# A change to a kernel

A Trainium2 kernel in Tile for eight cores. Each change is traced through the code before it is run; then its result is given, and at the end why.

## The inputs

From the reference program:

~~~python
D_MODEL = 2048
BATCH = 1
SEQ = 256
DEPTH = 2
N_META = 16
BLOCK = 128
META_PAD = BLOCK - N_META
SB_HEADS = 8
SB_HEAD_DIM = 128
SB_W = SB_HEADS * SB_HEAD_DIM
MLA_HEADS = 8
Q_LORA = 512
KV_LORA = 256
NOPE_DIM = 128
ROPE_DIM = 64
V_DIM = 128
MLA_W = MLA_HEADS * V_DIM
ROPE_THETA = 10000.0
D_FF = 5632
CONV_W = 3
EPS = 1e-6
IN_WIDTHS = (SB_W, SB_W, SB_W, Q_LORA, KV_LORA, ROPE_DIM, D_MODEL, D_MODEL)
D_IN = SB_W * 3 + Q_LORA + KV_LORA + ROPE_DIM + 2 * D_MODEL
kernel_name = "hybrid_stickbreak_mla_convglu"
_drawn_inputs = setup_float32
def setup_float32(seed: int = 0) -> dict:
    key = jax.random.key(0)
    ks = jax.random.split(key, 20)
    f32 = jnp.float32
    def nrm(k, shape, scale):
        return jax.random.normal(k, shape, f32) * scale
    def gain(k, shape):
        return 1.0 + 0.02 * jax.random.normal(k, shape, f32)
    return {
        "x": nrm(ks[0], (BATCH, SEQ, D_MODEL), 1.0),
        "meta_tokens": nrm(ks[1], (N_META, D_MODEL), 1.0),
        "norm_mix": gain(ks[2], (DEPTH, D_MODEL)),
        "w_in": nrm(ks[3], (DEPTH, D_MODEL, D_IN), D_MODEL ** -0.5),
        "q_norm": gain(ks[4], (DEPTH, Q_LORA)),
        "w_uq": nrm(ks[5], (DEPTH, Q_LORA, MLA_HEADS * (NOPE_DIM + ROPE_DIM)), Q_LORA ** -0.5),
        "kv_norm": gain(ks[6], (DEPTH, KV_LORA)),
        "w_ukv": nrm(ks[7], (DEPTH, KV_LORA, MLA_HEADS * (NOPE_DIM + V_DIM)), KV_LORA ** -0.5),
        "w_sb_out": nrm(ks[8], (DEPTH, SB_W, D_MODEL), SB_W ** -0.5),
        "w_mla_out": nrm(ks[9], (DEPTH, MLA_W, D_MODEL), MLA_W ** -0.5),
        "w_o": nrm(ks[10], (DEPTH, D_MODEL, D_MODEL), D_MODEL ** -0.5),
        "norm_ffn": gain(ks[11], (DEPTH, D_MODEL)),
        "w_up": nrm(ks[12], (DEPTH, D_MODEL, 2 * D_FF), D_MODEL ** -0.5),
        "conv_w": nrm(ks[13], (DEPTH, CONV_W, 2 * D_FF), CONV_W ** -0.5),
        "conv_b": nrm(ks[14], (DEPTH, 2 * D_FF), 0.02),
        "w_down": nrm(ks[15], (DEPTH, D_FF, D_MODEL), D_FF ** -0.5),
        "final_norm": gain(ks[16], (D_MODEL,)),
    }
def setup_float32(seed=0):
    import zlib
    import numpy as np
    out = dict(_drawn_inputs(seed))
    spreads = {}
    factors = {'norm_mix': 4.095,
     'q_norm': 8.0,
     'kv_norm': 8.0,
     'norm_ffn': 2.799,
     'conv_b': 2.814,
     'final_norm': 2.895}
    for name, (base, spread) in spreads.items():
        noise = np.random.default_rng([zlib.crc32(name.encode()), seed]).standard_normal(out[name].shape)
        drawn = base * np.exp(spread * noise) if base else spread * noise
        out[name] = __import__('jax').numpy.asarray(drawn.astype(out[name].dtype))
    for name, factor in factors.items():
        out[name] = (out[name] * factor).astype(out[name].dtype)
    return out
def setup_inputs():
    return {k: jnp.asarray(v).astype(jnp.bfloat16) for k, v in setup_float32(0).items()}
~~~

## The kernel

This version passes the check below.

~~~python
import numpy as np
import ml_dtypes
import concourse.bass as bass
from concourse import mybir
BF = mybir.dt.bfloat16
HF = mybir.dt.float16
F32 = mybir.dt.float32
ACT = mybir.ActivationFunctionType
ALU = mybir.AluOpType
AX = mybir.AxisListType
A8 = ("core_a", "core_b", "hbm")
G8 = [list(range(8))]
EPS = 1e-6
T = 272
META = 16
TT = [(0, 16), (16, 144), (144, 272)]
CHUNKS = [(0, 144), (144, 272)]
FF = 704
NEG = -1e30
def input_shard_spec():
    return {
        "norm_ffn": (None, A8),
        "final_norm": (A8,),
        "w_uq": (None, None, A8),
        "w_ukv": (None, None, A8),
        "w_sb_out": (None, None, A8),
        "w_mla_out": (None, None, A8),
        "w_o": (None, None, A8),
        "w_down": (None, None, A8),
    }
def _consts():
    bf = ml_dtypes.bfloat16
    k = np.arange(128)
    ident = np.eye(128)
    perm = np.zeros((128, 128))
    for m in range(64):
        perm[m, m] = 1
    for m in range(64, 96):
        perm[m - 32, m] = 1
    for m in range(96, 128):
        perm[m - 96, m] = 1
    dup = (k[:, None] % 64 == k[None, :] % 64).astype(float)
    ntri = -(k[:, None] >= k[None, :]).astype(float)
    negsb = np.where(k[:, None] < k[None, :], 0.0, NEG)
    negml = np.where(k[None, :] <= k[:, None], 0.0, NEG)
    cb = np.concatenate([ident, perm, dup, ntri, negsb, negml], axis=1).astype(bf)
    half = 32
    freqs = (10000.0 ** (-np.arange(half, dtype=np.float32) / half)).astype(np.float32)
    ang = np.arange(T, dtype=np.float32)[:, None] * freqs[None, :]
    c, s = np.cos(ang).T, np.sin(ang).T
    tb = np.concatenate([c, c, -s, s], axis=0).astype(np.float32)
    return cb, tb
def kernel(tc, ins, outs):
    nc = tc.nc
    V, S, PE, GP, SP = nc.vector, nc.scalar, nc.tensor, nc.gpsimd, nc.sync
    out = outs[0]
    pid = SP.partition_id()
    cb_np, tb_np = _consts()
    cb_d = nc.inline_tensor(cb_np, name="cbtab")
    tb_d = nc.inline_tensor(tb_np, name="tbtab")
    par = np.arange(16)[:, None] % 2
    sel_d = nc.inline_tensor(np.concatenate([np.repeat(par == 0, 128, 1), np.repeat(par == 1, 128, 1)], 1).astype(np.float32), name="seltab")
    S.preload_act_table_set("natural_log_exp_and_others")
    from contextlib import ExitStack
    with ExitStack() as es:
        cp = es.enter_context(tc.sbuf_pool(name="cst", bufs=1))
        wp = es.enter_context(tc.sbuf_pool(name="wts", bufs=1))
        ap1 = es.enter_context(tc.sbuf_pool(name="act1", bufs=1))
        wk = es.enter_context(tc.sbuf_pool(name="work", bufs=2))
        pm = es.enter_context(tc.psum_pool(name="pm", bufs=5))
        pz = es.enter_context(tc.psum_pool(name="pz", bufs=3))
        def psum(name, dt=F32, pool=None):
            return (pool or pm).tile([128, 512] if dt == F32 else [128, 1024], dt, name=name, tag="z" if pool is pz else "b")
        SYNC = mybir.DependencyInfo(mybir.DependencyClass.Sync, mybir.DependencyReason.DATA)
        DEPTH = 3
        hist = []
        hold = []
        def ld(out_, in_):
            d = SP.dma_start(out=out_, in_=in_)
            if hold:
                tc.add_manual_dep(d.ins, hold.pop().ins.name, SYNC, reason="load behind an exchange")
            if len(hist) >= DEPTH:
                tc.add_manual_dep(d.ins, hist[-DEPTH].ins.name, SYNC, reason="load depth")
            hist.append(d)
            if small:
                small.pop(0)()
            return d
        small = []
        def tmpf(name, n):
            return wk.tile([128, n], F32, name=name, tag="tf", bufs=7)
        def tmpb(name, n, p=128):
            return wk.tile([p, n], HF, name=name, tag="tbf", bufs=12)
        W = [dict(), dict()]
        cb = cp.tile([128, 768], BF, name="cb")
        S.dma_start(out=cb[:, 0:128], in_=cb_d[:, 0:128])
        gm = cp.tile([16, 128], BF, name="gm")
        SP.dma_start(out=gm[:], in_=ins["norm_mix"][0].rearrange("(a p) -> a p", p=128))
        gl = cp.tile([32, 128], BF, name="gl")
        V.memset(gl[:], 1.0)
        xtok = []
        def load_x(i):
            ts, te = TT[i]
            t_ = wp.tile([128, 8, 256], BF, name=f"xtok{i}", tag=f"wd{i}")
            v_ = t_[0:te - ts].rearrange("p a b -> p (a b)")
            SP.dma_start(out=v_, in_=ins["meta_tokens"][:, :] if i == 0 else ins["x"][0, ts - META:te - META, :])
            xtok.append(v_)
        load_x(0)
        load_x(1)
        def load_gl():
            for l in range(2):
                SP.dma_start(out=gl[16 + 2 * l:18 + 2 * l, :], in_=ins["norm_mix"][l, bass.ds(pid * 256, 256)].rearrange("(a p) -> a p", p=128))
                S.dma_start(out=gl[20 + 2 * l:22 + 2 * l, :], in_=ins["norm_ffn"][l].rearrange("(a p) -> a p", p=128))
                SP.dma_start(out=gl[26 + l:27 + l, 0:64], in_=ins["q_norm"][l:l + 1, bass.ds(pid * 64, 64)])
                SP.dma_start(out=gl[26 + l:27 + l, 64:96], in_=ins["kv_norm"][l:l + 1, bass.ds(pid * 32, 32)])
        S.dma_start(out=cb[:, 128:768], in_=cb_d[:, 128:768])
        S.dma_start(out=gl[24:26, :], in_=ins["final_norm"][:].rearrange("(a p) -> a p", p=128))
        ident, perm, dup, ntri, negsb, negml = [cb[:, 128 * i:128 * i + 128] for i in range(6)]
        cf = cp.tile([128, 256], F32, name="cf")
        V.tensor_copy(out=cf[:], in_=cb[:, 256:512])
        dupf, ntrif = cf[:, 0:128], cf[:, 128:256]
        idh = cp.tile([128, 128], HF, name="idh")
        V.tensor_copy(out=idh[:], in_=ident)
        tb = cp.tile([128, T], F32, name="tb")
        S.dma_start(out=tb[:], in_=tb_d[:, :])
        nonesf = cp.tile([128, 128], F32, name="nonesf")
        V.memset(nonesf[:], -1.0)
        sel2 = cp.tile([128, 2], BF, name="sel2")
        V.memset(sel2[:], 0.0)
        V.memset(sel2[0:64, 0:1], 1.0 / 512)
        V.memset(sel2[64:96, 1:2], 1.0 / 256)
        nones = cp.tile([128, 128], BF, name="nones")
        V.memset(nones[:], -1.0)
        o2048 = cp.tile([128, 128], BF, name="o2048")
        V.memset(o2048[:], 1.0 / 2048)
        onesf = cp.tile([128, 128], F32, name="onesf")
        V.memset(onesf[:], 1.0)
        epst = cp.tile([128, 1], F32, name="epst")
        V.memset(epst[:], EPS)
        sel16 = cp.tile([16, 2, 128], F32, name="sel16")
        S.dma_start(out=sel16[:].rearrange("p a b -> p (a b)"), in_=sel_d[:, :])
        pgm = psum("pgm", BF)
        PE.transpose(pgm[:, 0:16], gm[:], ident[0:16, 0:16])
        gmix = cp.tile([128, 16], F32, name="gmix")
        V.tensor_copy(out=gmix[:], in_=pgm[:, 0:16])
        gall = cp.tile([128, 32], F32, name="gall")
        def trans_gl():
            pgl = psum("pgl", BF)
            PE.transpose(pgl[:, 0:32], gl[:], ident[0:32, 0:32])
            V.tensor_copy(out=gall[:], in_=pgl[:, 0:32])
        def load_c(l):
            src = ins["w_in"][l].rearrange("(k p) c -> p k c", p=128)
            wc = wp.tile([128, 16, 104], BF, name=f"wc{l}", tag="wc")
            ld(wc[:, :, 0:64], src[:, :, bass.ds(pid * 64 + 3072, 64)])
            ld(wc[:, :, 64:96], src[:, :, bass.ds(pid * 32 + 3584, 32)])
            ld(wc[:, :, 96:104], src[:, :, bass.ds(pid * 8 + 3840, 8)])
            W[l]["c"] = wc
        def load_qkv(l):
            src = ins["w_in"][l].rearrange("(k p) c -> p k c", p=128)
            for i, n in enumerate("qkv"):
                w = wp.tile([128, 16, 128], BF, name=f"w{n}{l}", tag=f"w{n}")
                for hf in range(2):
                    ld(w[:, 8 * hf:8 * hf + 8], src[:, 8 * hf:8 * hf + 8, bass.ds(pid * 128 + 1024 * i, 128)])
                W[l][n] = w
        def load_gate(l):
            src = ins["w_in"][l].rearrange("(k p) c -> p k c", p=128)
            for i in range(2):
                w = wp.tile([128, 16, 256], BF, name=f"wg{i}{l}", tag=f"wg{i}")
                for hf in range(2):
                    ld(w[:, 8 * hf:8 * hf + 8], src[:, 8 * hf:8 * hf + 8, bass.ds(pid * 256 + 3904 + 2048 * i, 256)])
                W[l][f"g{i}"] = w
        def load_lora(l):
            uq = wp.tile([128, 4, 256], BF, name=f"uq{l}", tag="uq")
            ukv = wp.tile([128, 2, 256], BF, name=f"ukv{l}", tag="ukv")
            wu = ins["w_uq"][l].rearrange("(q a) c -> q a c", a=4)
            ld(uq[:, :, 0:192], wu)
            SP.dma_start(out=uq[:, :, 192:224], in_=wu[:, :, 160:192])
            SP.dma_start(out=uq[:, :, 224:256], in_=wu[:, :, 128:160])
            ld(ukv[:], ins["w_ukv"][l].rearrange("(q a) c -> q a c", a=2))
            W[l]["uq"], W[l]["ukv"] = uq, ukv
        def load_br(l):
            for n, key in (("sb", "w_sb_out"), ("ml", "w_mla_out")):
                w = wp.tile([128, 8, 256], BF, name=f"w{n}{l}", tag=f"w{n}")
                ld(w[:], ins[key][l].rearrange("(k p) c -> p k c", p=128))
                W[l][n] = w
        def load_wo(l):
            w = wp.tile([128, 16, 256], BF, name=f"wo{l}", tag="wo")
            src = ins["w_o"][l].rearrange("(k p) c -> p k c", p=128)
            for hf in range(2):
                ld(w[:, 8 * hf:8 * hf + 8], src[:, 8 * hf:8 * hf + 8])
            W[l]["o"] = w
        def up_off(jj):
            return 640 if jj == 10 else (jj % 2) * 768 + 128 * (jj // 2)
        def cwi(jj, t):
            i = 40 + t if jj == 10 else 20 * (jj % 2) + 5 * t + jj // 2
            return slice(i, i + 1)
        SEG = ((0, 704, 0), (704, 64, 5632 + 640), (768, 640, 5632))
        def load_cw(l):
            cw4 = wk.tile([44, 128], BF, name=f"cw4{l}", tag="cw4", bufs=2)
            def put(dst, src):
                small.append(lambda: SP.dma_start(out=dst, in_=src))
            for o, b in ((0, 0), (20, 5632)):
                put(cw4[o:o + 15, :], ins["conv_w"][l][:, bass.ds(pid * FF + b, 640)].rearrange("t (j f) -> t j f", f=128))
                put(cw4[o + 15:o + 20, :], ins["conv_b"][l, bass.ds(pid * FF + b, 640)].rearrange("(j f) -> j f", f=128))
            for o, b in ((0, 640), (64, 5632 + 640)):
                put(cw4[40:43, o:o + 64], ins["conv_w"][l][:, bass.ds(pid * FF + b, 64)])
                put(cw4[43:44, o:o + 64], ins["conv_b"][l:l + 1, bass.ds(pid * FF + b, 64)])
            W[l]["cw4"] = cw4
        def trans_cw(l):
            pc = psum(f"pcw{l}", BF)
            PE.transpose(pc[:, 0:44], W[l]["cw4"][:], ident[0:44, 0:44])
            cw = wk.tile([128, 44], F32, name=f"cw{l}", tag="cw", bufs=1)
            V.tensor_copy(out=cw[:, 0:20], in_=pc[:, 0:20])
            V.tensor_scalar(cw[:, 20:40], pc[:, 20:40], 0.5, None, ALU.mult)
            V.tensor_copy(out=cw[0:64, 40:44], in_=pc[0:64, 40:44])
            V.tensor_scalar(cw[64:128, 40:44], pc[64:128, 40:44], 0.5, None, ALU.mult)
            W[l]["cw"] = cw
        def load_up(l):
            ups = []
            src = ins["w_up"][l].rearrange("(k p) c -> p k c", p=128)
            for q in range(4):
                w = wp.tile([128, 4, 2 * FF], BF, name=f"wup{q}{l}", tag=f"wup{q}")
                for o, n_, b in SEG:
                    ld(w[:, :, o:o + n_], src[:, 4 * q:4 * q + 4, bass.ds(pid * FF + b, n_)])
                ups.append(w)
            W[l]["up"] = ups
        def load_down(l):
            dn = []
            src = ins["w_down"][l].rearrange("(r f) c -> f r c", r=8)
            for j in range(5):
                w = wp.tile([128, 8, 256], BF, name=f"wd{j}{l}", tag=f"wd{j}")
                ld(w[:], src[128 * j:128 * j + 128])
                dn.append(w)
            w = wp.tile([128, 4, 256], BF, name=f"wd5{l}", tag="wd5")
            ld(w[:], ins["w_down"][l].rearrange("(r f) c -> r f c", r=8)[:, 640:704].rearrange("r (p a) c -> r p a c", a=4))
            dn.append(w)
            W[l]["dn"] = dn
        h = ap1.tile([128, 2, T], F32, name="hres")
        xu = ap1.tile([128, 11, T + 2], HF, name="xu")
        V.memset(xu[:, :, 0:2], 0.0)
        NC = [ce - cs for cs, ce in CHUNKS]
        hgt = [ap1.tile([128, 16 * NC[c] + 16], HF, name=f"hg{c}", tag=f"hg{c}") for c in range(2)]
        sst = [ap1.tile([128, NC[c]], F32, name=f"ss{c}", tag=f"ss{c}") for c in range(2)]
        for s_ in sst:
            V.memset(s_[:], 0.0)
        def hgv(c, n):
            return hgt[c][:, 0:16 * n].rearrange("p (r a t) -> p r a t", r=8, a=2)
        ext = [ap1.tile([128, 32 * NC[c]], HF, name=f"ex{c}", tag=f"ex{c}") for c in range(2)]
        u4t = [ap1.tile([128, 12 * NC[c]], HF, name=f"u4{c}", tag=f"u4{c}") for c in range(2)]
        def exv(t, c, o, r, n):
            return t[c][:, o * n:(o + r) * n].rearrange("p (r t) -> p r t", r=r)
        def osb(c, n):
            return exv(ext, c, 0, 8, n)
        def oml(c, n):
            return exv(ext, c, 8, 8, n)
        def mrg(c, n):
            return ext[c][:, 16 * n:32 * n].rearrange("p (r a t) -> p r a t", r=8, a=2)
        def ub(c, j, n):
            return exv(ext, c, 8 * j, 8, n) if j < 4 else exv(u4t, c, 8 * (j - 4), 8 if j == 4 else 4, n)
        finbuf = [hgt[c][:, 0:8 * 258].rearrange("p (r f) -> p r f", r=8) for c in range(2)]
        cqb = [ap1.tile([128, 2, 4, NC[c]], HF, name=f"cq{c}") for c in range(2)]
        ckb = [ap1.tile([128, 2, 2, NC[c]], HF, name=f"ck{c}") for c in range(2)]
        krb = [ap1.tile([64, 2, NC[c]], HF, name=f"kr{c}") for c in range(2)]
        cst = [ap1.tile([16, NC[c]], F32, name=f"cst{c}") for c in range(2)]
        shared = [t[:] for t in hgt + sst + ext + u4t + cqb + ckb + krb + cst]
        def send_h(c, gi, cs, ce):
            n = ce - cs
            hg = wk.tile([128, 2, n], HF, name="hgs", tag="hgs")
            for a in range(2):
                V.tensor_scalar(hg[:, a, :], h[:, a, cs:ce], gall[:, 16 + 2 * gi + a:17 + 2 * gi + a], None, ALU.mult)
            bcast(hgv(c, n), hg[:], "R p a t -> S p R a t")
            sq = wk.tile([128, 2, n], BF, name="sqs", tag="sqs")
            S.activation(sq[:], h[:, :, cs:ce], ACT.Square)
            return sq
        def send_ss(c, sq):
            n = sq.shape[2]
            ps = psum("pssq")
            for a in range(2):
                PE.matmul(ps[:, 0:n], lhsT=o2048[:], rhs=sq[:, a, :], start=a == 0, stop=a == 1)
            row = wk.tile([1, n], F32, name="ssrow", tag="ssrow", bufs=1)
            S.copy(row[:], ps[0:1, 0:n])
            bcast(sst[c][0:8, 0:n], row[:], "R p t -> S (R p) t")
        def rstd_from(ps, n, tag):
            ln = tmpf("lnt", n)
            S.activation(ln[:], ps, ACT.Ln, bias=epst[:])
            rs = wk.tile([128, n], F32, name=f"rs{tag}", tag=f"rs{tag}", bufs=2)
            S.activation(rs[:], ln[:], ACT.Exp, scale=-0.5)
            return rs
        def get_rstd(c, n, tag):
            ps = psum("prs")
            PE.matmul(ps[:, 0:n], lhsT=onesf[:], rhs=sst[c][:, 0:n], start=True, stop=True)
            return rstd_from(ps[:, 0:n], n, tag)
        def logsig(x, n, np_):
            na = tmpb("lsa", n, 128)
            V.scalar_tensor_tensor(na[:np_], x, -1.0, x, ALU.mult, ALU.min)
            e = tmpf("lse", n)
            S.activation(e[:np_], na[:np_], ACT.Exp)
            ln = tmpf("lsl", n)
            S.activation(ln[:np_], e[:np_], ACT.Ln, bias=1.0)
            ls = tmpf("lss", n)
            V.scalar_tensor_tensor(ls[:np_], x, 0.0, ln[:np_], ALU.min, ALU.subtract)
            return ls
        load_c(0)
        load_x(2)
        load_gl()
        load_qkv(0)
        lo = wp.tile([128, 4, 2 * FF], HF, name="hlo", tag="wup3")
        lov = [lo[:].rearrange("p a b -> p (a b)")[:, 16 * cs:16 * ce].rearrange("p (k t) -> p k t", k=16) for cs, ce in CHUNKS]
        xsl = wp.tile([128, 8, 256], BF, name="xsl", tag="wd4")
        ld(xsl[0:16, 0, :], ins["meta_tokens"][:, bass.ds(pid * 256, 256)])
        ld(xsl[:, 1:3, :], ins["x"][0, :, bass.ds(pid * 256, 256)].rearrange("(b p) c -> p b c", p=128))
        load_lora(0)
        load_gate(0)
        load_br(0)
        load_cw(0)
        load_cw(1)
        load_wo(0)
        cc = es.enter_context(tc.collective(replica_groups=G8, shared_outs=shared, sems=88))
        nsem = [0]
        def bcast(dst, src, pat, sizes=None):
            s_ = cc.sems[nsem[0]]
            nsem[0] += 1
            inc = cc.remote_dma_broadcast_einops(dst, src, remote_sem=s_, repeat=pat, sizes=sizes)
            cc.wait_inc(s_, inc, acquire=[dst])
        es.enter_context(tc.manual_schedule(engines={mybir.EngineType.PE}))
        rs0 = [wk.tile([128, CHUNKS[c][1] - CHUNKS[c][0]], F32, name=f"rs0{c}", tag="rsP", bufs=2) for c in range(2)]
        sqj = wp.tile([128, 8, 256], BF, name="sqj", tag="wd3")
        def x_chunk(c):
            cs, ce = CHUNKS[c]
            n = ce - cs
            pms = psum("pms", pool=pz)
            tl = [i for i in range(3) if cs <= TT[i][0] and TT[i][1] <= ce]
            for i in tl:
                ts, te = TT[i]
                m = te - ts
                ms = wk.tile([128, 1], F32, name="ms0", tag="ms0", bufs=3)
                S.activation(sqj[0:m].rearrange("p a b -> p (a b)"), xtok[i], ACT.Square, scale=2048.0 ** -0.5, accum_out=ms[0:m])
                dg = wk.tile([128, 128], F32, name="dg0", tag="P", bufs=2)
                V.tensor_scalar(dg[0:m, 0:m], ident[0:m, 0:m], ms[0:m], None, ALU.mult)
                PE.matmul(pms[:, ts - cs:te - cs], lhsT=onesf[0:m, :], rhs=dg[0:m, 0:m], start=True, stop=True)
            lnt = tmpf("ln0", n)
            S.activation(lnt[:], pms[:, 0:n], ACT.Ln, bias=epst[:])
            S.activation(rs0[c][:], lnt[:], ACT.Exp, scale=-0.5)
            for k in range(16):
                pt = psum(f"px{k}", BF)
                for i in tl:
                    ts, te = TT[i]
                    PE.transpose(pt[:, ts - cs:te - cs], xtok[i][:, 128 * k:128 * k + 128], ident[0:te - ts, 0:te - ts])
                hk = hgv(c, n)[:, k // 2, k % 2, :]
                S.activation(hk, pt[:, 0:n], ACT.Copy, scale=gmix[:, k:k + 1])
                V.scalar_tensor_tensor(lov[c][:, k, :], pt[:, 0:n], gmix[:, k:k + 1], hk, ALU.mult, ALU.subtract)
        for l in range(2):
            w = W[l]
            qs = 0 if l == 0 else 14
            us = 0 if l == 0 else 16
            QC = [(qs, 144), (144, 272)]
            UC = [(us, 144), (144, 272)]
            XF = F32 if l == 0 else HF
            qT = ap1.tile([128, T], HF, name="qT", tag="qT")
            kT = ap1.tile([128, T], HF, name="kT", tag="kT")
            vT = ap1.tile([128, T], HF, name="vT", tag="vT")
            vtok = ap1.tile([128, 3, 128], HF, name="vtok", tag="vtok")
            gts = ap1.tile([128, 4, T], HF, name="gts", tag="gts")
            qn = ap1.tile([128, T], XF, name="qn", tag="qn")
            qr = ap1.tile([128, T], XF, name="qr", tag="qr")
            kn = ap1.tile([128, T], XF, name="kn", tag="kn")
            kr = ap1.tile([128, T], XF, name="kr", tag="kr")
            vm = ap1.tile([128, T], HF, name="vm", tag="vm")
            vmtok = ap1.tile([128, 3, 128], HF, name="vmtok", tag="vmtok")
            nv = 2 - l
            rsP = list(rs0)
            rsP = list(rs0)
            if l == 1:
                p_sqB = sqB
            def proj(c, lhs, name, s0):
                cs, ce = CHUNKS[c]
                v = hgv(c, ce - cs)
                ps = psum(name)
                for k in range(16):
                    PE.matmul(ps[:, 0:ce - s0], lhsT=lhs(k), rhs=v[:, k // 2, k % 2, s0 - cs:], start=k == 0, stop=k == 15)
                return ps[:, 0:ce - s0], rsP[c][:, s0 - cs:]
            def p_c(c):
                cs, ce = CHUNKS[c]
                n = ce - cs
                v = hgv(c, n)
                ps = psum("pc")[:104, 0:n]
                for k in range(16):
                    PE.matmul(ps, lhsT=w["c"][:, k, :], rhs=v[:, k // 2, k % 2, :], start=k == 0, stop=l == 1 and k == 15)
                if l == 0:
                    for k in range(16):
                        PE.matmul(ps, lhsT=w["c"][:, k, :], rhs=lov[c][:, k, :], start=False, stop=k == 15)
                else:
                    rsP[c] = get_rstd(c, n, "P")
                rs = rsP[c]
                cn = tmpf("cn", n)
                V.tensor_tensor(cn[:104], ps, rs[:104], ALU.mult)
                csd = wk.tile([104, 2, n], HF, name="csd", tag="csd")
                gc = gall[0:104, 26 + l:27 + l]
                V.tensor_scalar(csd[:, 0, :], cn[:104], gc, None, ALU.mult)
                if l == 0:
                    V.scalar_tensor_tensor(csd[:, 1, :], cn[:104], gc, csd[:, 0, :], ALU.mult, ALU.subtract)
                for v in range(nv):
                    bcast(cqb[c][:, v], csd[0:64, v, :], "R (p a) t -> S (R p) a t", dict(p=16))
                    bcast(ckb[c][:, v], csd[64:96, v, :], "R (p a) t -> S (R p) a t", dict(p=16))
                    bcast(krb[c][:, v], csd[96:104, v, :], "R p t -> S (R p) t")
                csq = wk.tile([104, n], BF, name="csq", tag="csq", bufs=1)
                S.activation(csq[:], cn[:104], ACT.Square)
                return csq
            def p_csend(c, csq):
                cs, ce = CHUNKS[c]
                n = ce - cs
                psq = psum("pcsq")
                PE.matmul(psq[0:2, 0:n], lhsT=sel2[0:104, :], rhs=csq[:], start=True, stop=True)
                crow = wk.tile([2, n], F32, name="crow", tag="crow", bufs=1)
                S.copy(crow[:], psq[0:2, 0:n])
                bcast(cst[c][:], crow[:], "R p t -> S (R p) t")
            def p_q(c):
                s0, ce = QC[c]
                ps, rs = proj(c, lambda k: w["q"][:, k, :], "pq", s0)
                V.scalar_tensor_tensor(qT[:, s0:ce], ps, 128.0 ** -0.5, rs, ALU.mult, ALU.mult)
            def p_kv(c, n_, dst):
                cs, ce = CHUNKS[c]
                ps, rs = proj(c, lambda k: w[n_][:, k, :], "p" + n_, cs)
                V.tensor_tensor(dst[:, cs:ce], ps, rs, ALU.mult)
            def gate(c, m):
                s0, ce = QC[c]
                n = ce - s0
                ps, rs = proj(c, lambda k: w[f"g{m // 2}"][:, k, 128 * (m % 2):128 * (m % 2) + 128], "pg", s0)
                gx = tmpb("gx", n, 128)
                V.tensor_tensor(gx[:], ps, rs, ALU.mult)
                ls = logsig(gx[:], n, 128)
                S.activation(gts[:, m, s0:ce], ls[:], ACT.Exp)
            def vtrans(c, src, dst):
                cs, ce = CHUNKS[c]
                for t, (ts, te) in enumerate(TT):
                    if ts >= cs and te <= ce:
                        pt = psum("pvt", HF)
                        PE.transpose(pt[0:te - ts, 0:128], src[:, ts:te], idh[:])
                        S.copy(dst[0:te - ts, t, :], pt[0:te - ts, 0:128])
            def sb_attn(c):
                cs, ce = QC[c]
                n = ce - cs
                nk = 2 if c == 0 else 3
                zs, sps, q0s = [], [], []
                for t in range(nk):
                    ks, ke = TT[t]
                    kl = ke - ks
                    q0 = max(cs, ks) - cs
                    z = psum(f"pz{t}", pool=pz)
                    diag = ke > cs
                    PE.matmul(z[:kl, q0:n], lhsT=kT[:, ks:ke], rhs=qT[:, cs + q0:ce], start=True, stop=not diag)
                    if diag:
                        o = max(cs - ks, 0)
                        PE.matmul(z[:kl, q0:ke - cs], lhsT=ident[:kl, :kl], rhs=negsb[:kl, o:kl], start=False, stop=True)
                    zz = z[:kl, q0:n]
                    az = tmpf("az", n)
                    S.activation(az[:kl, q0:n], zz, ACT.Abs)
                    ez = tmpf("ez", n)
                    S.activation(ez[:kl, q0:n], az[:kl, q0:n], ACT.Exp, scale=-1.0)
                    lz = tmpf("lz", n)
                    S.activation(lz[:kl, q0:n], ez[:kl, q0:n], ACT.Ln, bias=1.0)
                    sp = wk.tile([128, n], F32, name="spz", tag=f"spz{t}", bufs=1)
                    V.scalar_tensor_tensor(sp[:kl, q0:n], zz, 0.0, lz[:kl, q0:n], ALU.max, ALU.add)
                    zs.append(z)
                    sps.append(sp)
                    q0s.append(q0)
                yield
                vtrans(c, vT, vtok)
                wts = []
                for t in range(nk):
                    kl = TT[t][1] - TT[t][0]
                    z = zs[t]
                    for t2 in range(t, nk):
                        kl2 = TT[t2][1] - TT[t2][0]
                        lhs = ntrif[:kl2, :kl] if t2 == t else nonesf[:kl2, :kl]
                        PE.matmul(z[:kl, q0s[t2]:n], lhsT=lhs, rhs=sps[t2][:kl2, q0s[t2]:n], start=False, stop=t2 == nk - 1,
                                  skip_group_check=True)
                    wt = wk.tile([128, n], HF, name="wtz", tag=f"wtz{t}", bufs=1)
                    S.activation(wt[:kl, q0s[t]:n], z[:kl, q0s[t]:n], ACT.Exp)
                    wts.append(wt)
                yield
                po = psum("po")
                for t in range(nk):
                    kl = TT[t][1] - TT[t][0]
                    PE.matmul(po[:, q0s[t]:n], lhsT=vtok[:kl, t, :], rhs=wts[t][:kl, q0s[t]:n], start=t == 0, stop=t == nk - 1)
                os_ = tmpb("os_", n, 128)
                S.copy(os_[:], po[:, 0:n])
                bcast(osb(c, n), os_[:], "R p t -> S p R t")
            def mla_attn(c):
                cs, ce = CHUNKS[c]
                n = ce - cs
                p1 = psum("pcs1")
                for i in range(2):
                    PE.matmul(p1[:, i * n:i * n + n], lhsT=sel16[:, i, :], rhs=cst[c][:], start=True, stop=True)
                lnc = wk.tile([128, 2 * n], F32, name="lnc", tag="lnc", bufs=1)
                S.activation(lnc[:], p1[:, 0:2 * n], ACT.Ln, bias=epst[:])
                rqk = wk.tile([128, 2 * n], F32, name="rqk", tag="rqk", bufs=1)
                S.activation(rqk[:], lnc[:], ACT.Exp, scale=-0.5)
                rq, rk = rqk[:, 0:n], rqk[:, n:2 * n]
                tbq = tmpf("tbq", n)
                V.tensor_tensor(tbq[:], tb[:, cs:ce], rq, ALU.mult)
                sc = 192.0 ** -0.5
                ps = psum("pkr")
                for v in range(nv):
                    PE.matmul(ps[:, 0:n], lhsT=perm[0:64, :], rhs=krb[c][:, v, :], start=v == 0, stop=v == nv - 1)
                kt = tmpf("krt", n) if l == 0 else tmpb("krt", n)
                V.tensor_tensor(kt[:], ps[:, 0:n], tb[:, cs:ce], ALU.mult)
                def lora(name, wt, o, src, m):
                    ps = psum(name)
                    for a in range(m * nv):
                        PE.matmul(ps[:, 0:n], lhsT=wt[:, a % m, o:o + 128], rhs=src[c][:, a // m, a % m, :], start=a == 0, stop=a == m * nv - 1)
                    return ps[:, 0:n]
                V.tensor_tensor(kn[:, cs:ce], lora("pkn", w["ukv"], 0, ckb, 2), rk, ALU.mult)
                V.tensor_tensor(vm[:, cs:ce], lora("pvm", w["ukv"], 128, ckb, 2), rk, ALU.mult)
                V.scalar_tensor_tensor(qn[:, cs:ce], lora("pqn", w["uq"], 0, cqb, 4), sc, rq, ALU.mult, ALU.mult)
                V.scalar_tensor_tensor(qr[:, cs:ce], lora("pqr", w["uq"], 128, cqb, 4), sc, tbq[:], ALU.mult, ALU.mult)
                ps = psum("pkr2")
                PE.matmul(ps[:, 0:n], lhsT=dupf if l == 0 else dup, rhs=kt[:], start=True, stop=True)
                S.copy(kr[:, cs:ce], ps[:, 0:n])
                yield
                vtrans(c, vm, vmtok)
                cs = QC[c][0]
                n = ce - cs
                PT = wk.tile([128, 3, n], HF, name="PT", tag="PT", bufs=1)
                qtl = []
                for t, (ts, te) in enumerate(TT):
                    if not (te > cs and te <= ce):
                        continue
                    q0 = max(ts, cs)
                    ql = te - q0
                    ps = psum("pS")
                    PE.matmul(ps[:ql, 0:te], lhsT=qn[:, q0:te], rhs=kn[:, 0:te], start=True, stop=False)
                    PE.matmul(ps[:ql, 0:te], lhsT=qr[:, q0:te], rhs=kr[:, 0:te], start=False, stop=False)
                    PE.matmul(ps[:ql, ts:te], lhsT=ident[:te - ts, q0 - ts:te - ts], rhs=negml[:te - ts, :te - ts], start=False, stop=True)
                    nm = wk.tile([128, 1], F32, name="nm", tag="nm")
                    V.tensor_reduce(nm[:ql], ps[:ql, 0:te], AX.X, ALU.max, negate=True)
                    P = wk.tile([128, T], HF, name="P", tag="P")
                    sm = wk.tile([128, 1], F32, name="sm", tag="sm")
                    S.activation(P[:ql, 0:te], ps[:ql, 0:te], ACT.Exp, bias=nm[:ql], accum_out=sm[:ql])
                    ri = wk.tile([128, 1], F32, name="ri", tag="ri")
                    V.reciprocal(ri[:ql], sm[:ql])
                    P2 = wk.tile([128, T], HF, name="P2", tag="P2")
                    V.tensor_scalar(P2[:ql, 0:te], P[:ql, 0:te], ri[:ql], None, ALU.mult)
                    qtl.append((t, q0, te, P2))
                yield
                for t, q0, te, P2 in qtl:
                    ql = te - q0
                    for t2 in range(t + 1):
                        s2, e2 = TT[t2]
                        pt = psum("pPT", HF)
                        PE.transpose(pt[0:e2 - s2, 0:ql], P2[:ql, s2:e2], idh[:ql, :ql])
                        V.tensor_copy(out=PT[0:e2 - s2, t2, q0 - cs:te - cs], in_=pt[0:e2 - s2, 0:ql])
                yield
                po = psum("pom")
                for t in range(2 if c == 0 else 3):
                    kl = TT[t][1] - TT[t][0]
                    q0 = max(cs, TT[t][0]) - cs
                    PE.matmul(po[:, q0:n], lhsT=vmtok[:kl, t, :], rhs=PT[:kl, t, q0:n], start=t == 0, stop=t == (1 if c == 0 else 2))
                om = tmpb("om", n, 128)
                S.copy(om[:], po[:, 0:n])
                bcast(oml(c, n), om[:], "R p t -> S p R t")
            def branch(c):
                cs, ce = QC[c]
                n = ce - cs
                ms = wk.tile([128, 2, n], HF, name="ms", tag="ms")
                for a in range(2):
                    ts_ = []
                    for i, (wn, ob) in enumerate((("sb", osb), ("ml", oml))):
                        ps = psum("pbr")
                        for k in range(8):
                            PE.matmul(ps[:, 0:n], lhsT=w[wn][:, k, 128 * a:128 * a + 128], rhs=ob(c, n)[:, k, :], start=k == 0, stop=k == 7)
                        t_ = tmpf("mt", n)
                        V.tensor_tensor(t_[:], ps[:, 0:n], gts[:, 2 * i + a, cs:ce], ALU.mult)
                        ts_.append(t_)
                    V.tensor_tensor(ms[:, a, :], ts_[0][:], ts_[1][:], ALU.add)
                bcast(mrg(c, n), ms[:], "R p a t -> S p R a t")
            def out_proj(c):
                cs, ce = QC[c]
                n = ce - cs
                for a in range(2):
                    ps = psum("pwo")
                    for k in range(16):
                        PE.matmul(ps[:, 0:n], lhsT=w["o"][:, k, 128 * a:128 * a + 128], rhs=mrg(c, n)[:, k // 2, k % 2, :], start=k == 0, stop=k == 15)
                    V.tensor_tensor(h[:, a, cs:ce], ps[:, 0:n], h[:, a, cs:ce], ALU.add)
                return send_h(c, 2 + l, cs, ce)
            rsF = [None, None]
            ya, yt, th, late, prev = {}, {}, {}, [], []
            def up_tile(c, jj):
                cs, ce = QC[c]
                n = ce - cs
                cw = w["cw"]
                ps = psum("pup")
                for k in range(16):
                    PE.matmul(ps[:, 0:n], lhsT=w["up"][k // 4][:, k % 4, up_off(jj):up_off(jj) + 128], rhs=hgv(c, n)[:, k // 2, k % 2, :],
                              start=k == 0, stop=k == 15)
                if rsF[c] is None:
                    rsF[c] = get_rstd(c, n, "F")
                V.tensor_tensor(xu[:, jj, 2 + cs:2 + ce], ps[:, 0:n], rsF[c][:], ALU.mult)
                cs, ce = UC[c]
                n = ce - cs
                y0 = tmpf("y0", n)
                S.activation(y0[:], xu[:, jj, 2 + cs:2 + ce], ACT.Identity, bias=cw[:, cwi(jj, 3)], scale=cw[:, cwi(jj, 2)])
                conv_rest()
                prev.append((c, jj, y0))
            def conv_rest():
                if not prev:
                    return
                c, jj, y0 = prev.pop()
                cs, ce = UC[c]
                n = ce - cs
                cw = w["cw"]
                y1 = tmpf("y1", n)
                V.scalar_tensor_tensor(y1[:], xu[:, jj, 1 + cs:1 + ce], cw[:, cwi(jj, 1)], y0[:], ALU.mult, ALU.add)
                y = tmpb("y", n, 128)
                V.scalar_tensor_tensor(y[:], xu[:, jj, cs:ce], cw[:, cwi(jj, 0)], y1[:], ALU.mult, ALU.add)
                yt[c, jj] = y
                for f in ([lambda: act_a(c, jj)] if jj % 2 == 0 else []) + ([lambda: glu(c, jj // 2)] if jj % 2 or jj == 10 else []):
                    if late is not None and rsF[1] is None:
                        late.append(f)
                    else:
                        f()
            def act_a(c, jj):
                n = UC[c][1] - UC[c][0]
                t_ = tmpb("th", n, 128)
                S.activation(t_[:], yt[c, jj][:], ACT.Tanh, scale=0.5)
                th[c, jj] = t_
            def glu(c, j):
                n = UC[c][1] - UC[c][0]
                m = 128 if j < 5 else 64
                a = yt[c, 2 * j]
                if j < 5:
                    g = yt[c, 2 * j + 1][:]
                else:
                    g = tmpb("ygc", n, 64)[:]
                    S.copy(g, a[64:128, :])
                yy = tmpb("yy", n, 128)
                V.tensor_tensor(yy[:m], a[:m], g, ALU.mult)
                u = tmpb("u", n, 128)
                V.scalar_tensor_tensor(u[:m], th[c, 2 * j][:m], 1.0, yy[:m], ALU.add, ALU.mult)
                bcast(ub(c, j, n), u[:m], "R p t -> S p R t" if j < 5 else "R (p a) t -> S (R p) a t", None if j < 5 else dict(p=16))
            def rstd_late():
                rsF[1] = get_rstd(1, QC[1][1] - QC[1][0], "F")
                for f in late:
                    f()
                late.clear()
            def down(c, mid=None):
                cs, ce = UC[c]
                n = ce - cs
                pss = [psum(f"pd{a}") for a in range(2)]
                for j in range(6):
                    nk = 8 if j < 5 else 4
                    for a in range(2):
                        for k in range(nk):
                            PE.matmul(pss[a][:, 0:n], lhsT=w["dn"][j][:, k, 128 * a:128 * a + 128], rhs=ub(c, j, n)[:, k, :],
                                      start=j == 0 and k == 0, stop=j == 5 and k == nk - 1)
                    if j == 1 and mid is not None:
                        mid()
                for a in range(2):
                    V.tensor_tensor(h[:, a, cs:ce], pss[a][:, 0:n], h[:, a, cs:ce], ALU.add)
            def send_final(c):
                ts, te = TT[1 + c]
                fin = wk.tile([128, 258], HF, name="fins", tag="fins", bufs=1)
                hg = wk.tile([128, 2, 128], HF, name="hgf", tag="hgs")
                sq = wk.tile([128, 2, 128], BF, name="sqf", tag="sqs")
                S.activation(sq[:], h[:, :, ts:te], ACT.Square)
                pt = psum("pft", HF)
                pq = psum("pfq")
                for a in range(2):
                    V.tensor_scalar(hg[:, a, :], h[:, a, ts:te], gall[:, 24 + a:25 + a], None, ALU.mult)
                    PE.transpose(pt[:, 128 * a:128 * a + 128], hg[:, a, :], idh[:])
                    PE.matmul(pq[:, 0:1], lhsT=sq[:, a, :], rhs=o2048[:, 0:1], start=a == 0, stop=a == 1)
                V.tensor_copy(out=fin[:, 0:256], in_=pt[:, 0:256])
                V.tensor_copy(out=fin[:, 256:257].bitcast(BF), in_=pq[:, 0:1])
                V.tensor_tensor(fin[:, 257:258].bitcast(BF), pq[:, 0:1], fin[:, 256:257].bitcast(BF), ALU.subtract)
                bcast(finbuf[c], fin[:], "R p f -> S p R f")
            if l == 0:
                x_chunk(0)
                trans_gl()
            cq0 = p_c(0)
            if l == 0:
                x_chunk(1)
            else:
                send_ss(1, p_sqB)
            p_q(0)
            p_csend(0, cq0)
            p_kv(0, "k", kT)
            sbA, sbB, mlA, mlB = sb_attn(0), sb_attn(1), mla_attn(0), mla_attn(1)
            cq1 = p_c(1)
            p_kv(0, "v", vT)
            p_csend(1, cq1)
            next(sbA)
            if l == 0:
                for a in range(2):
                    pt = psum(f"ph{a}", BF)
                    for i, (ts, te) in enumerate(TT):
                        PE.transpose(pt[:, ts:te], xsl[0:te - ts, i, 128 * a:128 * a + 128], ident[0:te - ts, 0:te - ts])
                    V.tensor_copy(out=h[:, a, :], in_=pt[:, 0:T])
                load_up(0)
                load_down(0)
            p_q(1)
            p_kv(1, "k", kT)
            next(sbA)
            p_kv(1, "v", vT)
            if l == 0:
                load_c(1)
                load_qkv(1)
            next(mlA)
            next(sbA, None)
            next(sbB)
            gate(0, 0)
            next(mlA)
            gate(0, 1)
            next(sbB)
            next(mlA)
            gate(0, 2)
            next(mlA, None)
            next(mlB)
            next(sbB, None)
            if l == 0:
                load_lora(1)
            gate(0, 3)
            next(mlB)
            gate(1, 0)
            gate(1, 1)
            next(mlB)
            branch(0)
            next(mlB, None)
            gate(1, 2)
            gate(1, 3)
            if l == 0:
                load_gate(1)
            trans_cw(l)
            with tc.manual_schedule(engines={mybir.EngineType.DVE, mybir.EngineType.Activation}):
                sqA = out_proj(0)
                branch(1)
                send_ss(0, sqA)
                if l == 0:
                    load_br(1)
                up_tile(0, 0)
                up_tile(0, 1)
                sqB = out_proj(1)
                if l == 0:
                    load_wo(1)
                up_tile(0, 2)
                send_ss(1, sqB)
                for jj in range(3, 6):
                    up_tile(0, jj)
                rstd_late()
                for jj in range(6, 11):
                    up_tile(0, jj)
                for jj in range(11):
                    up_tile(1, jj)
                conv_rest()
                if l == 0:
                    hold.append(cc.last_trigger)
                    load_up(1)
                    down(0)
                    S.preload_act_table_set("natural_log_exp_and_others")
                    sqA = send_h(0, 1, *CHUNKS[0])
                    down(1, lambda: send_ss(0, sqA))
                    load_down(1)
                    sqB = send_h(1, 1, *CHUNKS[1])
                else:
                    down(0)
                    S.preload_act_table_set("natural_log_exp_and_others")
                    down(1, lambda: send_final(0))
                    send_final(1)
        for c in range(2):
            fb = finbuf[c]
            ssv = hgt[c][:, 0:8 * 258].bitcast(BF).rearrange("p (r f) -> p r f", r=8)[:, :, 256:258]
            ms_ = wk.tile([128, 1], F32, name="fms", tag="fms")
            V.tensor_reduce(ms_[:], ssv, AX.XY, ALU.add)
            ln = wk.tile([128, 1], F32, name="fln", tag="fln")
            S.activation(ln[:], ms_[:], ACT.Ln, bias=epst[:])
            rs = wk.tile([128, 1], F32, name="frs", tag="frs")
            S.activation(rs[:], ln[:], ACT.Exp, scale=-0.5)
            ot = ext[c][:, 0:2048].bitcast(BF).rearrange("p (r f) -> p r f", r=8)
            V.tensor_scalar(ot, fb[:, :, 0:256], rs[:], None, ALU.mult)
            SP.dma_start(out=out[0, 128 * c:128 * c + 128, :].rearrange("p (r f) -> p r f", r=8), in_=ot)
~~~

## The check

Each version is built for the chip and then run in the instruction-level simulator with its race detector on. The run must end, and the outputs must be finite and agree with the reference within bounds. A version can fail by a data race, a semaphore race, a deadlock, NaN or inf, wrong values, a read of memory that it has not written, or a refusal by the build. The simulator fills memory that was never written with NaN and refuses most reads of bytes that still belong to an earlier tile. Tile gives a tile its slot at its first write; tiles of one tag take their slots in the order in which the code first writes them, while other ready work may be reordered; a deadlock over slots is found when the kernel is built.

## Change 1, to the kernel above

~~~diff
--- before.py
+++ after.py
@@ -165,8 +165,8 @@
             src = ins["w_in"][l].rearrange("(k p) c -> p k c", p=128)
             for i in range(2):
                 w = wp.tile([128, 16, 256], BF, name=f"wg{i}{l}", tag=f"wg{i}")
-                for hf in range(2):
-                    ld(w[:, 8 * hf:8 * hf + 8], src[:, 8 * hf:8 * hf + 8, bass.ds(pid * 256 + 3904 + 2048 * i, 256)])
+                for hf in range(4):
+                    ld(w[:, 4 * hf:4 * hf + 4], src[:, 4 * hf:4 * hf + 4, bass.ds(pid * 256 + 3904 + 2048 * i, 256)])
                 W[l][f"g{i}"] = w
         def load_lora(l):
             uq = wp.tile([128, 4, 256], BF, name=f"uq{l}", tag="uq")
@@ -180,13 +180,15 @@
         def load_br(l):
             for n, key in (("sb", "w_sb_out"), ("ml", "w_mla_out")):
                 w = wp.tile([128, 8, 256], BF, name=f"w{n}{l}", tag=f"w{n}")
-                ld(w[:], ins[key][l].rearrange("(k p) c -> p k c", p=128))
+                src = ins[key][l].rearrange("(k p) c -> p k c", p=128)
+                for hf in range(2):
+                    ld(w[:, 4 * hf:4 * hf + 4], src[:, 4 * hf:4 * hf + 4])
                 W[l][n] = w
         def load_wo(l):
             w = wp.tile([128, 16, 256], BF, name=f"wo{l}", tag="wo")
             src = ins["w_o"][l].rearrange("(k p) c -> p k c", p=128)
-            for hf in range(2):
-                ld(w[:, 8 * hf:8 * hf + 8], src[:, 8 * hf:8 * hf + 8])
+            for hf in range(4):
+                ld(w[:, 4 * hf:4 * hf + 4], src[:, 4 * hf:4 * hf + 4])
             W[l]["o"] = w
         def up_off(jj):
             return 640 if jj == 10 else (jj % 2) * 768 + 128 * (jj // 2)
@@ -220,7 +222,9 @@
             for q in range(4):
                 w = wp.tile([128, 4, 2 * FF], BF, name=f"wup{q}{l}", tag=f"wup{q}")
                 for o, n_, b in SEG:
-                    ld(w[:, :, o:o + n_], src[:, 4 * q:4 * q + 4, bass.ds(pid * FF + b, n_)])
+                    for i in range(1 if n_ == 64 else 2):
+                        ks = slice(0, 4) if n_ == 64 else slice(2 * i, 2 * i + 2)
+                        ld(w[:, ks, o:o + n_], src[:, 4 * q:4 * q + 4][:, ks, bass.ds(pid * FF + b, n_)])
                 ups.append(w)
             W[l]["up"] = ups
         def load_down(l):
@@ -228,7 +232,8 @@
             src = ins["w_down"][l].rearrange("(r f) c -> f r c", r=8)
             for j in range(5):
                 w = wp.tile([128, 8, 256], BF, name=f"wd{j}{l}", tag=f"wd{j}")
-                ld(w[:], src[128 * j:128 * j + 128])
+                for i in range(2):
+                    ld(w[:, 4 * i:4 * i + 4], src[128 * j:128 * j + 128, 4 * i:4 * i + 4])
                 dn.append(w)
             w = wp.tile([128, 4, 256], BF, name=f"wd5{l}", tag="wd5")
             ld(w[:], ins["w_down"][l].rearrange("(r f) c -> r f c", r=8)[:, 640:704].rearrange("r (p a) c -> r p a c", a=4))
@@ -324,30 +329,43 @@
         es.enter_context(tc.manual_schedule(engines={mybir.EngineType.PE}))
         rs0 = [wk.tile([128, CHUNKS[c][1] - CHUNKS[c][0]], F32, name=f"rs0{c}", tag="rsP", bufs=2) for c in range(2)]
         sqj = wp.tile([128, 8, 256], BF, name="sqj", tag="wd3")
-        def x_chunk(c):
+        def x_chunk(c, pcs):
             cs, ce = CHUNKS[c]
             n = ce - cs
-            pms = psum("pms", pool=pz)
             tl = [i for i in range(3) if cs <= TT[i][0] and TT[i][1] <= ce]
-            for i in tl:
-                ts, te = TT[i]
-                m = te - ts
-                ms = wk.tile([128, 1], F32, name="ms0", tag="ms0", bufs=3)
-                S.activation(sqj[0:m].rearrange("p a b -> p (a b)"), xtok[i], ACT.Square, scale=2048.0 ** -0.5, accum_out=ms[0:m])
-                dg = wk.tile([128, 128], F32, name="dg0", tag="P", bufs=2)
-                V.tensor_scalar(dg[0:m, 0:m], ident[0:m, 0:m], ms[0:m], None, ALU.mult)
-                PE.matmul(pms[:, ts - cs:te - cs], lhsT=onesf[0:m, :], rhs=dg[0:m, 0:m], start=True, stop=True)
-            lnt = tmpf("ln0", n)
-            S.activation(lnt[:], pms[:, 0:n], ACT.Ln, bias=epst[:])
-            S.activation(rs0[c][:], lnt[:], ACT.Exp, scale=-0.5)
+            mss = {}
+            def square(i):
+                m = TT[i][1] - TT[i][0]
+                mss[i] = wk.tile([128, 1], F32, name="ms0", tag="ms0", bufs=3)
+                S.activation(sqj[0:m].rearrange("p a b -> p (a b)"), xtok[i], ACT.Square, scale=2048.0 ** -0.5, accum_out=mss[i][0:m])
+            def latents(k):
+                PE.matmul(pcs, lhsT=W[0]["c"][:, k, :], rhs=hgv(c, n)[:, k // 2, k % 2, :], start=k == 0, stop=False)
+                PE.matmul(pcs, lhsT=W[0]["c"][:, k, :], rhs=lov[c][:, k, :], start=False, stop=k == 15)
+            if c == 0:
+                square(0)
             for k in range(16):
-                pt = psum(f"px{k}", BF)
+                pt = psum(f"px{k}", BF, pool=pz)
                 for i in tl:
                     ts, te = TT[i]
                     PE.transpose(pt[:, ts - cs:te - cs], xtok[i][:, 128 * k:128 * k + 128], ident[0:te - ts, 0:te - ts])
                 hk = hgv(c, n)[:, k // 2, k % 2, :]
                 S.activation(hk, pt[:, 0:n], ACT.Copy, scale=gmix[:, k:k + 1])
                 V.scalar_tensor_tensor(lov[c][:, k, :], pt[:, 0:n], gmix[:, k:k + 1], hk, ALU.mult, ALU.subtract)
+                if k >= 2:
+                    latents(k - 2)
+            square(tl[-1])
+            latents(14)
+            latents(15)
+            pms = psum("pms", pool=pz)
+            for i in tl:
+                ts, te = TT[i]
+                m = te - ts
+                dg = wk.tile([128, 128], F32, name="dg0", tag="P", bufs=2)
+                V.tensor_scalar(dg[0:m, 0:m], ident[0:m, 0:m], mss[i][0:m], None, ALU.mult)
+                PE.matmul(pms[:, ts - cs:te - cs], lhsT=onesf[0:m, :], rhs=dg[0:m, 0:m], start=True, stop=True)
+            lnt = tmpf("ln0", n)
+            S.activation(lnt[:], pms[:, 0:n], ACT.Ln, bias=epst[:])
+            S.activation(rs0[c][:], lnt[:], ACT.Exp, scale=-0.5)
         for l in range(2):
             w = W[l]
             qs = 0 if l == 0 else 14
@@ -383,12 +401,11 @@
                 n = ce - cs
                 v = hgv(c, n)
                 ps = psum("pc")[:104, 0:n]
-                for k in range(16):
-                    PE.matmul(ps, lhsT=w["c"][:, k, :], rhs=v[:, k // 2, k % 2, :], start=k == 0, stop=l == 1 and k == 15)
                 if l == 0:
+                    x_chunk(c, ps)
+                else:
                     for k in range(16):
-                        PE.matmul(ps, lhsT=w["c"][:, k, :], rhs=lov[c][:, k, :], start=False, stop=k == 15)
-                else:
+                        PE.matmul(ps, lhsT=w["c"][:, k, :], rhs=v[:, k // 2, k % 2, :], start=k == 0, stop=k == 15)
                     rsP[c] = get_rstd(c, n, "P")
                 rs = rsP[c]
                 cn = tmpf("cn", n)
@@ -673,18 +690,19 @@
                 V.tensor_tensor(fin[:, 257:258].bitcast(BF), pq[:, 0:1], fin[:, 256:257].bitcast(BF), ALU.subtract)
                 bcast(finbuf[c], fin[:], "R p f -> S p R f")
             if l == 0:
-                x_chunk(0)
+                with tc.manual_schedule(engines={mybir.EngineType.DVE, mybir.EngineType.Activation}):
+                    cq0 = p_c(0)
+                    cq1 = p_c(1)
                 trans_gl()
-            cq0 = p_c(0)
-            if l == 0:
-                x_chunk(1)
             else:
+                cq0 = p_c(0)
                 send_ss(1, p_sqB)
             p_q(0)
             p_csend(0, cq0)
             p_kv(0, "k", kT)
             sbA, sbB, mlA, mlB = sb_attn(0), sb_attn(1), mla_attn(0), mla_attn(1)
-            cq1 = p_c(1)
+            if l == 1:
+                cq1 = p_c(1)
             p_kv(0, "v", vT)
             p_csend(1, cq1)
             next(sbA)
@@ -700,9 +718,6 @@
             p_kv(1, "k", kT)
             next(sbA)
             p_kv(1, "v", vT)
-            if l == 0:
-                load_c(1)
-                load_qkv(1)
             next(mlA)
             next(sbA, None)
             next(sbB)
@@ -715,8 +730,6 @@
             next(mlA, None)
             next(mlB)
             next(sbB, None)
-            if l == 0:
-                load_lora(1)
             gate(0, 3)
             next(mlB)
             gate(1, 0)
@@ -726,19 +739,21 @@
             next(mlB, None)
             gate(1, 2)
             gate(1, 3)
-            if l == 0:
-                load_gate(1)
             trans_cw(l)
             with tc.manual_schedule(engines={mybir.EngineType.DVE, mybir.EngineType.Activation}):
                 sqA = out_proj(0)
                 branch(1)
                 send_ss(0, sqA)
-                if l == 0:
-                    load_br(1)
                 up_tile(0, 0)
                 up_tile(0, 1)
                 sqB = out_proj(1)
                 if l == 0:
+                    hold.append(cc.last_trigger)
+                    load_c(1)
+                    load_qkv(1)
+                    load_lora(1)
+                    load_gate(1)
+                    load_br(1)
                     load_wo(1)
                 up_tile(0, 2)
                 send_ss(1, sqB)
~~~

### Trace

1. The hunks, in the diff's order.
 a. `load_gate`: 2 loads of 8 k-rows become 4 loads of 4; tiles `wg0`, `wg1`.
 b. `load_br` and `load_wo`: loads cut in two and four.
 c. `load_up`: each wide segment is cut in two by `ks`; the 64-wide segment stays whole. Tiles `wup0` to `wup3`.
 d. `load_down`: five loads are cut in two by r.
 e. `x_chunk(c, pcs)`: transposes move to `pz`; latent matmuls into `pcs` are interleaved; squares and `pms` change place.
 f. `p_c`: at l=0 it calls `x_chunk(c, ps)`; at l=1 it keeps one 16-step group.
 g. Layer head: at l=0, `p_c(0)` and `p_c(1)` run inside a manual DVE and Activation block, and `trans_gl()` follows. At l=1 the calls stay apart.
 h. Layer-1 weight loads move to after `out_proj(1)`, behind `hold.append(cc.last_trigger)`.

2. Hunks a to d: do the pieces cover their tiles? Gate and `wo`: hf=0 covers 0:4, hf=1 covers 4:8, hf=3 covers 12:16. Branch: 0:4 and 4:8. `load_up`: ks 0:2 and 2:4 for widths 704 and 640, and 0:4 for 64; columns 0:704, 704:768 and 768:1408 are all filled. `load_down`: 0:4 and 4:8. Shapes agree on both sides and each partition is still dim 0. These close.

3. The `small` list drains one closure per `ld`. `load_cw` queues 4+4=8 per layer, 16 for both. After them come `load_wo(0)` with 4 loads and `load_up(0)` with 4·(2+1+2)=20, so all 16 have been popped before `load_up(0)` ends. `trans_cw(0)` is traced after that, so `cw4` has its writers. Closed.

4. Hunk e, chunk 0: n=144, `tl=[0,1]`. `square(0)` comes before the loop and `square(tl[-1])` is `square(1)`, so `mss[0]` and `mss[1]` exist before `dg`. Chunk 1: `tl=[2]`, `square(2)` only. Tag `ms0` has 3 bufs for 3 tiles. Closed.

5. Latents: k=0 and 1 issue none; k=2 issues `latents(0)` with `start=True`; k=15 issues `latents(13)`; 14 and 15 follow, the last with `stop=True`. Each `latents(j)` reads `hgv` and `lov[c][:, j]`, written at trip j by ACT and DVE. Does `first_mm` harm another group? The transposes go to `pz` tiles while `pc` is a `pm` tile; each is one 2 KiB bank, and the Trainium skill's PSUM page bounds the cleared zero region by the bank. Closed.

6. Do the three `pz` slots jam? px3 needs px0 released by ACT's copy and DVE's subtraction of trip 0. PE's order is px0, px1, px2, latents(0), px3, and latents(0) needs the same two writers. ACT holds `square(0)`, then the trips in order; DVE holds the trips in order. `pms` takes a slot after px13. No instruction there needs a later one. Closed.

7. `rs0[c]` is read in `p_c` as `rsP[c]`. `x_chunk` writes it by its last activation before returning, and `ps` is closed by `latents(15)`. The read of `cn` is ordered behind both.

8. Hunk g: is every operand of `p_c` written by then? `p_c` has `gc = gall[0:104, 26 + l:27 + l]` and then `V.tensor_scalar(csd[:, 0, :], cn[:104], gc, None, ALU.mult)`. At l=0 this reads column 26 of `gall`. The writers of `gall`: `gall = cp.tile([128, 32], F32, name="gall")` has no memset after it, and the only write is `V.tensor_copy(out=gall[:], in_=pgl[:, 0:32])` inside `trans_gl`.

9. When is `trans_gl` called? Before the change the order was `x_chunk(0)`, `trans_gl()`, `p_c(0)`, so the copy was traced ahead of the read. After it, the order is `p_c(0)`, `p_c(1)`, then `trans_gl()`. There is no other call, and defining the function at the top emits nothing. `V.memset(gl[:], 1.0)` writes `gl`, the bf16 source, and not `gall`; the `load_gl` DMAs write `gl` too.

10. Could scheduling put the copy first? Dependencies are drawn from the order in which the code accesses the tile: the scalar read comes first, so the later copy is a write after a read and must stay behind it. The manual block also fixes DVE in code order, with both chunks' reads inside it. So on every schedule the reads of `gall` precede its first write. There are four such reads: `csd[:, 0]` and `csd[:, 1]` for each chunk. The tile has not even been given a slot, since that comes at the first write.

11. How does it show? The operand is a read of memory nobody has written. If the bytes were read anyway, they would be NaN fill, and `csd` would carry NaN to all cores by `bcast`. The never-written read itself comes earlier than any such NaN.

12. A second question in the same hunk: `csq` has `bufs=1`, and `cq1` is now made before `p_csend(0, cq0)` reads `cq0`. ACT's second Square must wait for the PE matmul in `p_csend(0)`. PE reaches it after `p_c(1)`'s matmuls, the `trans_gl` transpose and `p_q(0)`. Those need `rs0`, `pm` slots freed by DVE, and nothing that ACT does after the second Square. The second Square is the last ACT instruction of the block. No cycle appears there. `csd` has two bufs for two chunks, so it also fits.

13. Hunk h: `hold.pop()` is taken by the first `ld` of `load_c(1)`, so the list is empty before the later append for `load_up(1)`. The trigger is that of the `send_h` in `out_proj(1)`, already issued. The loads are traced after the layer-0 readers of `wc`, `wq`, `uq`, `wg`, `wsb` and `wo`, so the reused slots have finished readers behind them. `W[1]` entries exist before layer 1. The count of `bcast` calls is unchanged against `sems=88`. Closed.

14. Weighing: the load splits, the interleaved latents, the `csq` slot and the moved loads close. One fault is certain on every schedule: `gall` is read by both `p_c` calls of layer 0 before `trans_gl` writes it. The forecast is a refused read of never-written memory, met first in `p_c(0)`. NaN on the way, or a scheduler stall over the missing slot, are lesser alternatives in how it could be reported.

Verdict before the run: it reads memory that it has not written, or goes out of bounds (chance of passing: 3 in 100).

### Result

The version read memory that it had not written, or went out of bounds.

~~~text
concourse.bass_interp.WorkerFailure: Worker process crashed during simulation: 1 (exit code 1), 2 (exit code 1), 3 (exit code 1), 4 (exit code 1), 5 (exit code 1), 6 (exit code 1), 7 (exit code 1), 8 (exit code 1)
Worker 1 raised RuntimeError: Attempt to read data for sbuf tensor gall_153 (id: 22) accessed memory that's uninitialized
(The other workers' errors are in this exception's `raised`, and on stderr.)
~~~

## Trying a fix

Steps 8 to 10 found it: worker 1's uninitialized `gall_153` (id 22) is their `gall`, and all eight workers crashed. A repair must trace `trans_gl()` before the first `gc` read; placing it after chunk 0's `x_chunk` keeps the original position and both early `p_c` calls.

~~~diff
--- before.py
+++ after.py
@@ -404,4 +404,6 @@
                 if l == 0:
                     x_chunk(c, ps)
+                    if c == 0:
+                        trans_gl()
                 else:
                     for k in range(16):
@@ -694,5 +696,4 @@
                     cq0 = p_c(0)
                     cq1 = p_c(1)
-                trans_gl()
             else:
                 cq0 = p_c(0)
~~~

The copy into `gall` now precedes the reads in both chunks, and the manual DVE order keeps it there. `pgl` needs one of five `pm` slots, with only `pgm`, `pc` and it in use. Its transpose waits only for `gl` loads. The remaining risk is a fault hidden so far: the single `csq` slot in the manual block, or the layer-1 loads behind the exchange. Neither shows a cycle, so passing is likely. Chance of passing: 82 in 100.

The patched version passed the check.

The run confirms that the early `gall` reads were the fault and that no fault hidden behind them fails the check; it was not run on a chip. The patch cures it at a small price in freedom: the transpose into `pgl` now stands between the chunks in PE's order, and the copy into `gall` stands inside the manual block, in DVE's fixed order. Calling `trans_gl()` before the `with` block would also put the write first (not run). "Its transpose waits only for `gl` loads" is false: it also stands behind chunk 0's `pms` matmuls. No hunk was tested alone.

## Why change 1 failed

A tile's first access in code order has to be a write, since a later write can only be ordered behind the read. The rule comes from the code and the run. Before the change, `trans_gl()` between `x_chunk(0)` and `p_c(0)` protected the read. A chip would be harmed too: VectorE would scale layer 0's latents by whatever bytes lay there, losing the gains of `q_norm` and `kv_norm` (not run).

The trace in hindsight. The forecast was right. Step 8 decided it by looking for every writer of `gall`; steps 9 and 10 fixed the order.

Step 12 holds. In `p_c(1)` the Square into `csq` is the last ACT instruction written in the block, and `pgl`, a `pm` tile that DVE's copy empties, is among the "`pm` slots freed by DVE". The patched version moves `pgl` ahead of chunk 1 and closes no cycle.

Recounts hold: 8 closures per layer, 20 loads in `load_up`, 4 early reads of `gall`. The patched version keeps the load splits, the interleaved latents, the `csq` order and the moved loads, so together they pass in the simulator. Step 10's remark on the missing slot was not how it was reported.

To carry over. When a block that a setup call used to follow is folded into a function, list every tile that function reads and check that each one's first write still comes earlier in code order.
